# A change to a kernel

A Trainium2 kernel in Tile. Each change is traced through the code before it is run; then its result is given, and at the end why.

## The inputs

From the reference program:

~~~python
D_MODEL = 1024
BATCH = 1
SEQ = 512
DEPTH = 1
HEAD_DIM = 64
H_NSA = 4
H_DIL = 6
H_SB = 6
DIL_PAIRS = ((128, 1), (512, 4), (2048, 16))
N_DIL_GROUPS = len(DIL_PAIRS)
H_PER_DIL = H_DIL // N_DIL_GROUPS
CMP_LEN = 32
CMP_STRIDE = 16
CMP_HIDDEN = 128
SEL_BLOCK = 64
SEL_TOPK = 16
WIN_NSA = 512
Q_BLOCK = 128
D_FF = 4 * D_MODEL
N_SOFTMAX_HEADS = H_NSA + H_DIL
RMS_EPS = 1e-6
NEG_INF = -1e30
FORCE_BONUS = 1e4
NSA_Q_W = H_NSA * HEAD_DIM
NSA_KV_W = 6 * HEAD_DIM
NSA_GATE_W = 3 * H_NSA
DIL_W = 3 * H_DIL * HEAD_DIM
SB_W = 3 * H_SB * HEAD_DIM
D_PROJ = NSA_Q_W + NSA_KV_W + NSA_GATE_W + DIL_W + SB_W
PROJ_SPLITS = (NSA_Q_W, NSA_Q_W + NSA_KV_W, NSA_Q_W + NSA_KV_W + NSA_GATE_W,
               NSA_Q_W + NSA_KV_W + NSA_GATE_W + DIL_W)
D_CAT = (H_NSA + H_PER_DIL + H_SB) * HEAD_DIM
DEPTH_2 = 2
CHUNK = 64
N_MIXERS = 2
RWKV_HEAD = 64
RWKV_HEADS = D_MODEL // RWKV_HEAD
DECAY_LORA = 64
AAA_LORA = 64
MV_LORA = 32
GATE_LORA = 160
GN_EPS = 64e-5
CONV_WIDTH = 31
def setup_inputs(seed=0):
    out = dict(first_inputs(seed))
    for name, value in second_inputs(seed + 1).items():
        if name != "x":
            out[name + "_2"] = value
    return out
def setup_inputs(seed=0):
    import zlib
    import numpy as np
    out = dict(_drawn_inputs(seed))
    spreads = {}
    factors = {'norm_mix': 3.493,
     'qk_gain_nsa': 8.0,
     'qk_gain_dil': 8.0,
     'cmp_pe': 2.995,
     'mem_norm_g_2': 8.0,
     'norm_xattn_g_2': 8.0,
     'rwkv_w1_2': 3.434,
     'rwkv_w2_2': 3.43,
     'rwkv_ln_g_2': 3.316,
     'rwkv_ln_b_2': 8.0,
     'conv_b_in_2': 7.59,
     'conv_dw_b_2': 4.285,
     'conv_ln_g_2': 2.875,
     'conv_ln_b_2': 8.0,
     'conv_b_out_2': 5.16}
    for name, (base, spread) in spreads.items():
        noise = np.random.default_rng([zlib.crc32(name.encode()), seed]).standard_normal(out[name].shape)
        drawn = base * np.exp(spread * noise) if base else spread * noise
        out[name] = jnp.asarray(drawn.astype(out[name].dtype))
    for name, factor in factors.items():
        out[name] = (out[name] * factor).astype(out[name].dtype)
    return out
~~~

## The kernel

This version passes the check below. Parts that the changes do not touch are left out, as marked.

~~~python
import numpy as np
from functools import partial
from contextlib import ExitStack, contextmanager
from itertools import zip_longest
import concourse.bacc as bacc
import concourse.bass as bass
import concourse.tile as tile
from concourse import mybir
from concourse.bass_utils import run_bass_kernel_spmd
F32 = mybir.dt.float32
F32R = mybir.dt.float32r
BF = mybir.dt.bfloat16
# ... lines 13 to 15 left out
PSUM = bass.MemoryType.PSUM
P = 128
S = 512
D = 1024
KT = 8
# ... lines 21 to 163 left out
    def tile(self, shape, dt, **k):
        n = int(np.prod(shape[1:]))
        per = LINE // mybir.dt.size(dt)
        if n % per == 0:
            return self.pool.tile(shape, dt, **k)
        t = self.pool.tile([shape[0], -(-n // per) * per], dt, **k)[:, :n]
        if len(shape) == 2:
            return t
        names = "abc"[:len(shape) - 1]
        return t.rearrange(f"p ({' '.join(names)}) -> p {' '.join(names)}", **dict(zip(names[1:], shape[2:])))
class K:
    def __init__(self, ctx, tc, I, at):
        self.tc, self.nc, self.I, self.at = tc, tc.nc, I, at
# ... lines 177 to 199 left out
        nc, I = self.nc, self.I
# ... lines 201 to 232 left out
    def v(self, name, i=0, rows=slice(0, P)):
        o, n = self.at[name]
        return self.vecs[rows, o + i:o + i + 1]
    def load_x(self):
        self.gain, self.xs = None, []
# ... lines 238 to 240 left out
        for k in range(KT):
            self.x.append(xp.tile([P, S], F32, name=f"x{k}"))
# ... lines 243 to 247 left out
    def psum(self, s, n, name="mm"):
        self.mm = self.pool(s, name=name, bufs=n, space=PSUM)
# ... lines 250 to 298 left out
    def mm3(self, ps, wh, wl, xh, xl, start, stop, skip=False):
        nc = self.nc
        nc.tensor.matmul(ps, wl, xh, start=start, stop=False, skip_group_check=skip)
        nc.tensor.matmul(ps, wh, xl, start=False, stop=False, skip_group_check=skip)
        nc.tensor.matmul(ps, wh, xh, start=False, stop=stop, skip_group_check=skip)
    def lin_fm(self, w, xs, m, n=P, order=None, nt=S, ps=None):
        if ps is None:
            ps = self.mm.tile([P, S], F32, name="ps")[:, :nt]
        wh, wl = w
        last = len(xs) - 1
        for k, (xh, xl) in enumerate(xs):
            kk = order[k] if order else k
            self.mm3(ps, wh[:, kk, m * P:m * P + n], wl[:, kk, m * P:m * P + n], xh, xl, k == 0, k == last)
        return ps
    def lin_outer(self, ws, xs, order=None):
        pss = [self.mm.tile([P, S], F32, name="ps") for _ in range(2 * len(ws))]
        last = len(xs) - 1
        for k, (xh, xl) in enumerate(xs):
            kk = order[k] if order else k
# ... lines 318 to 322 left out
    def lin_tm(self, w, xs, n, outer=False):
        wh, wl = w
        last = len(xs) - 1
        for tiles in [range(4)] if outer else [[i] for i in range(4)]:
            pss = [self.mm.tile([P, S], F32, name="ps")[:, :n] for _ in tiles]
# ... lines 328 to 332 left out
    def rstd_from(self, pool, ps, tag, n=S, eps=1e-6, out=None, scale=1.0, bias="lnh", bufs=1):
# ... lines 334 to 336 left out
        nc.scalar.activation(t, ps, AF.Ln, scale=scale, bias=self.epsc[eps] if eps else 0.0)
        h = tile("_h")
        nc.scalar.activation(h, t, AF.Exp, scale=-0.5, bias=self.epsc[bias])
# ... lines 340 to 348 left out
    def rstd_steps(self, pool, ps, tag, n=S, eps=1e-6, scale=1.0, bias="lnh"):
        nc = self.nc
        t = pool.tile([P, n], F32, name=tag + "_t", bufs=1)
        nc.scalar.activation(t, ps, AF.Ln, scale=scale, bias=self.epsc[eps] if eps else 0.0)
        h = pool.tile([P, n], F32, name=tag + "_h", bufs=1)
        nc.scalar.activation(h, t, AF.Exp, scale=-0.5, bias=self.epsc[bias])
        t = pool.tile([P, n], F32, name=tag + "_t", bufs=1)
        nc.scalar.activation(t, h, AF.Square, scale=2.0)
# ... lines 357 to 373 left out
        self.gain, self.xs, self.acc = gain, [], None
# ... lines 375 to 405 left out
    def rms_end(self, sums, halves=False):
        pool, acc, tags = sums
        self.rstd = out = self.st.tile([P, S], F32, name="rms")
        for c, tag in zip(HALVES if halves else (slice(0, S),), (tags[1][:-2], "g")):
            ps = self.mm.tile([P, S], F32, name="ps")[:, c]
# ... lines 411 to 416 left out
    def tile(self, shape, dt=F32, name=None, bufs=1):
        if name not in self.at:
            self.at[name] = self.n
            self.n += shape[1]
        return self.t[:shape[0], self.at[name]:self.at[name] + shape[1]]
# ... lines 422 to 424 left out
    def tile(self, shape, dt, name):
        i = self.n[name] = self.n.get(name, -1) + 1
        return self.pools[i % len(self.pools)].tile(shape, dt, name=name)
def first_block(ctx, k):
# ... lines 429 to 441 left out
    rcol, gq = small[:, 48:56], small[:, 56:58]
# ... lines 443 to 454 left out
    with ExitStack() as s1:
# ... lines 456 to 461 left out
        xs, xt = [], sq + sk + stk
# ... lines 463 to 475 left out
        def qknorm(ps, gains, outs, scale=1.0):
# ... lines 477 to 481 left out
                ms = k.mm.tile([P, S], F32, name="ps")
# ... lines 483 to 491 left out
        def token_major(b, w=None):
# ... lines 493 to 495 left out
            for i, ps in enumerate(k.lin_tm(w, xs, n, outer=b == 0)):
                if b + i == 0:
                    k.rms_end(sums)
                    psc = k.mm.tile([P, S], F32, name="ps")
# ... lines 500 to 503 left out
                if b == 3:
                    nc.scalar.activation(gate[:, i], ps[:, 128:140], AF.Copy, scale=rcol[:, i:i + 1])
            if b == 3:
                k.tables(nc.scalar.activation(gate, gate, AF.Sigmoid))
        def feature_major(b, w=None):
            rstd = k.rstd
            w = w or k.weights(k.I["w_in_fm"][b], 256, cut=2)
            for m in range(2):
# ... lines 512 to 515 left out
                if f < 6 and m == 0:
                    nc.vector.scalar_tensor_tensor(sq[b], ps, 0.125, rstd, op0=ALU.mult, op1=ALU.mult)
                elif f < 6:
                    nc.vector.tensor_tensor(sk[b], ps, rstd, op=ALU.mult)
# ... lines 520 to 522 left out
                elif f == 8:
                    for j in range(2):
                        r = hs[j]
                        nc.vector.tensor_tensor(stk[j][0:64], ps[r], rstd[r], op=ALU.mult)
# ... lines 527 to 537 left out
        def compress():
# ... lines 539 to 542 left out
            for j in range(2):
                rhs = room("y0h").rearrange("p (l n) -> p l n", n=32)
                o0, _ = k.at[f"pe{j}"]
                src = bass.AP(tensor=stk[j].tensor, offset=stk[j].offset, ap=[list(stk[j].ap[0]), [2, 16], [16, 31]])
                nc.vector.tensor_tensor(rhs[:, :, :31], src,
                                        k.vecs[:, o0:o0 + 16].unsqueeze(2).to_broadcast([P, 16, 31]), op=ALU.add)
# ... lines 549 to 586 left out
            nc.vector.tensor_tensor(s3[:, :, :31], s3[:, :, :31], cm.unsqueeze(2).to_broadcast([P, 16, 31]), op=ALU.subtract)
# ... lines 588 to 593 left out
            nc.vector.tensor_tensor(s3[:, :, :31], s3[:, :, :31], cl.unsqueeze(2).to_broadcast([P, 16, 31]), op=ALU.mult)
            yield sc, vc
        def stick_breaking(pr):
            ap = sbp
            o = op.tile([P, S], F32, name="o")
            for h in range(2):
                r = hs[h]
                vcol = slice((2 * pr + h) * 64, (2 * pr + h) * 64 + 64)
                spl = []
                for j in (3, 2, 1, 0):
# ... lines 604 to 609 left out
                    nc.scalar.activation(t[:, :n], t[:, :n], AF.Exp, scale=-1.0)
# ... lines 611 to 616 left out
                    spl.append((j, g, gh))
                    for jj, gg, ggh in spl:
# ... lines 619 to 622 left out
                        if m > P:
                            nc.tensor.matmul(z[:, off:n], c["r_" + wt], gg, start=False, stop=False, skip_group_check=True)
                            nc.tensor.matmul(z[:, off:n], c["r_" + wt], ggh, start=False, stop=last, skip_group_check=True)
                        else:
                            nc.tensor.matmul(z[:, off:n], c[wt], gg, start=False, stop=last, skip_group_check=True)
                    a = ap.tile([P, S], F32, name="sb_a")
                    nc.scalar.activation(a[:, :n], z[:, :n], AF.Exp)
                    nc.tensor.matmul(o[r, j * P:], V[:, j, vcol], a[:, :n], start=(j == 3), stop=(j == 0), skip_group_check=True)
# ... lines 631 to 638 left out
        k.psum(sps, 4)
# ... lines 640 to 642 left out
        mem_ = mem_begin(k, mp, xp, tp, rcol[:, 4:6])
# ... lines 644 to 648 left out
        wkv = [e(sm, name=n, bufs=2, side="right") for n in ("wr", "wh")]
# ... lines 650 to 661 left out
        mem = mem_.send(lambda: sp.tile([P, S], F32, name="s"))
        k.wr, k.wh = wkv
        units = mem_kv(k, *mem)
        for _ in range(EARLY_UNITS):
            next(units)(lambda: k.mm.tile([P, S], F32, name="ps"), lambda: tp.tile([P, S], F32, name="sq_qk", bufs=1)[:, :256], lo_on=nc.gpsimd)
# ... lines 667 to 669 left out
    def pair(srcs, dsts, o, vs, start, stop):
        for src, dst, copy in zip(srcs, dsts, (nc.scalar.copy, nc.vector.tensor_copy)):
            last = copy(dst, src)
        for h in range(2):
            i = nc.tensor.matmul(o[hs[h]], vs[h], dsts[h], start=start, stop=stop, skip_group_check=True)
# ... lines 675 to 677 left out
    def transpose_pv(probs, o, vsl, starts, stop):
        js = sorted({j for _, j in probs[0]}, reverse=True)
        for j in js:
# ... lines 681 to 683 left out
            for h in range(2):
                pt = sp.tile([P, S], F32, name="s")
                for i in qs:
                    nc.tensor.transpose(pt[:, (i - lo) * P:(i - lo) * P + P], probs[h][i, j], c["ident"])
                pts.append(pt[:, :n * P])
                dst.append(ap.tile([P, S], F32, name="pts", bufs=4)[:, :n * P])
            pair(pts, dst, o[:, lo * P:(lo + n) * P], [V[:, j, v] for v in vsl],
                 starts and j == js[0], stop and j == js[-1])
    for pr in range(2):
        o = op.tile([P, S], F32, name="o")
        pts, dst = [], []
        for hh in range(2):
            pt = sp.tile([P, S], F32, name="s")
            for i in range(4):
                nc.tensor.transpose(pt[:31, i * P:i * P + P], sc[:, 2 * pr + hh, i, :31], c["ident"])
            pts.append(pt[:31])
            dst.append(ap.tile([P, S], F32, name="p3", bufs=4)[:31])
        pair(pts, dst, o, [vc, vc], True, True)
        for br in range(2):
# ... lines 703 to 722 left out
            transpose_pv(probs, o, [slice(vo, vo + 64)] * 2, False, br == 1)
# ... lines 724 to 726 left out
    pr_ = [[{}, {}] for _ in range(3)]
    for hh in range(2):
        for i in range(4):
# ... lines 730 to 732 left out
            for g in range(3):
# ... lines 734 to 743 left out
                zs.append((z, lo, nb))
            nc.vector.tensor_reduce(nm[:, 3:4], nm[:, 0:3], axis=AX.X, op=ALU.max, negate=True)
            ps_ = []
            for g in range(3):
# ... lines 748 to 750 left out
                ps_.append(p)
            nc.vector.tensor_reduce(l[:, 3:4], l[:, 0:3], axis=AX.X, op=ALU.add)
            nc.vector.reciprocal(l[:, 3:4], l[:, 3:4])
            for g in range(3):
                z, lo, nb = zs[g]
                nc.vector.tensor_scalar(ps_[g], ps_[g], l[:, 3:4], None, op0=ALU.mult)
                for b in range(nb):
                    pr_[g][hh][i, lo + b] = ps_[g][:, b * P:b * P + P]
    for g in (2, 0, 1):
        vo = [512 + (2 * g + hh) * 64 for hh in range(2)]
# ... lines 761 to 767 stand in the diff
    so = ExitStack()
    k.wpool(so, side="right")
    yr = e(so, name="fb_yr", bufs=1, side="right")
    for m in range(KT):
        nc.sync.dma_start(k.x[m], k.I["x"][m])
    for i in range(3):
        t = yr.tile([P, S], F32, name="yt", bufs=2)
        nc.sync.dma_start(t, ysc[i])
# ... lines 776 to 778 left out
        ps = k.lin_fm(w, [ys[i] for i in (3, 4, 5, 0, 1)], 0, ps=fl.tile([P, S], F32, name="fl"))
        nc.vector.tensor_tensor(k.x[m], ps, k.x[m], op=ALU.add)
    w = k.weights(k.I["w_outt"], D)
    st.close()
    s0.close()
    with ExitStack() as s1:
        k.psum(s1, 8)
# ... lines 786 to 796 left out
def residual(k, blocks, xs, order=None, bias=None, outer=False, gain=None, halves=False):
# ... lines 798 to 800 left out
    for b in range(4):
        w = k.weights(blocks[b], 256)
        if outer and b == 0:
            pss = k.lin_outer([w], xs, order)
        for m in range(2):
# ... lines 806 to 812 left out
            ps = pss[i] if outer and b == 0 else k.lin_fm(w, xs, m, order=order)
# ... lines 814 to 819 left out
def mlp(k):
    nc, tc = k.nc, k.tc
    with ExitStack() as s1:
        hp = [k.pool(s1, name=f"ml_h{i}", bufs=1) for i in range(2)]
        tp = k.pool(s1, name="ml_t", bufs=2)
        xs, sums = k.normed("norm_mlp")
        for ch in range(4):
            hid = []
            for b in range(4):
                w = k.weights(k.I["w_up"][ch * 4 + b], 256)
                pss = [k.lin_fm(w, xs, m) for m in range(2)]
                if ch + b == 0:
                    rstd = k.rms_end(sums)
                for m, ps in enumerate(pss):
                    t = tp.tile([P, S], F32, name="h_t")
                    nc.vector.scalar_tensor_tensor(t, ps, 0.0, rstd, op0=ALU.max, op1=ALU.mult)
                    f = 2 * b + m
                    nc.scalar.activation(t, t, AF.Square)
                    hid.append(k.split(hp[ch % 2], t, f"hid{f}"))
            residual(k, k.I["w_down"][ch * 4:ch * 4 + 4], hid, outer=True, gain="" if ch == 3 else None, halves=ch == 3)
        k.rms_end(k.squares(tp, "h_t"), True)
def mem_begin(k, xp, qp, tp, rcol):
    nc, xs, acc = k.nc, [], None
    for i in range(KT):
        t = xp.tile([P, 256], F32, name="mem", bufs=2)
        nc.sync.dma_start(t, k.I["mem"][i])
        xs.append(k.split(xp, t, f"mg{i}", gain=k.v("mem_norm", i), shape=[P, 256]))
        q = qp.tile([P, S], F32, name="rms_t", bufs=2)[:, :256]
        nc.scalar.activation(q, t, AF.Square)
        if acc is not None:
            a, q = q, q if i < KT - 1 else xp.tile([P, 256], F32, name="mem", bufs=2)
            nc.vector.tensor_tensor(q, acc, a, op=ALU.add)
        acc = q
    bank = yield
    ps = bank()
    nc.tensor.matmul(ps[:, :256], k.c["ones_d"], acc, start=True, stop=True)
    rstd = k.rstd_from(tp, ps[:, :256], "qkn", 256, out=xp.tile([P, 256], F32, name="mem", bufs=2))
    psc = bank()
    for i in range(2):
        nc.tensor.transpose(psc[:, i * P:i * P + P], rstd[:, i * P:i * P + P], k.c["ident"])
    nc.vector.tensor_copy(rcol, psc.rearrange("p (i q) -> p i q", q=P)[:, :2, 0])
    yield xs, rstd, rcol
def mem_kv(k, xs, rstd, rcol):
    nc, tc = k.nc, k.tc
    KB = 2
    k.kmem = tc.dram_tile([2, KT, P, 256], F32, name="kmem")
    k.vmem = tc.dram_tile([2, 2, P, D], F32, name="vmem")
    def unit(l, b, bank, out, **on):
        ps = bank()
        pss = [ps[:, :256], ps[:, 256:]]
        for kk in range(0, KT, KB):
            wh, wl = k.weights(k.I[f"xkv{l}"][b][:, kk * 256:(kk + KB) * 256], 256, **on)
            for j, ps in enumerate(pss):
                c = slice(j * P, j * P + P)
                for i in range(KB):
                    st, sp = kk + i + j == 0, j == 1 and kk + i == KT - 1
                    xh, xl = xs[kk + i]
                    if b < 4:
                        k.mm3(ps, wh[:, i, c], wl[:, i, c], xh, xl, st, sp, True)
                    else:
                        k.mm3(ps, xh[:, c], xl[:, c], wh[:, i], wl[:, i], st, sp, True)
        for j, ps in enumerate(pss):
            t = out()
            if b < 4:
                nc.vector.tensor_tensor(t, ps, rstd, op=ALU.mult)
                nc.sync.dma_start(k.kmem[l, 2 * b + j], t)
            else:
                nc.scalar.activation(t, ps, AF.Copy, scale=rcol[:, j:j + 1])
                nc.sync.dma_start(k.vmem[l, j, :, (b - 4) * 256:(b - 3) * 256], t)
    for l in range(2):
        for b in range(8):
            yield partial(unit, l, b)
def xattn(k, l):
    nc, tc, c = k.nc, k.tc, k.c
    with ExitStack() as s1:
        op = k.pool(s1, name="xa_o", bufs=1)
        os = []
        with ExitStack() as s2:
            k.psum(s2, 3)
            sp = k.pool(s2, name="xa_s", bufs=5, space=PSUM)
            kvp = k.pool(s2, name="xa_kv", bufs=1)
            lp = k.pool(s2, name="xa_l", bufs=2)
            xs, sums = k.normed(f"norm_xattn{l}")
            qp = k.pool(s2, name="xa_q", bufs=2)
            def query(h):
                w = k.ahead.pop(0) if k.ahead else k.weights(k.I[f"xq{l}"][h], 256, lo_on=nc.gpsimd if h == 1 else None)
                bank = (lambda: sp.tile([P, S], F32, name="xpt", tag="xpt", bufs=2)) if h == 1 else lambda: None
                return [k.lin_fm(w, xs, m, ps=bank()) for m in range(2)]
            def scaled(pss):
                q = []
                for m, ps in enumerate(pss):
                    t = k.xg.tile([P, S], F32, name="rms_t", bufs=2)
                    nc.vector.scalar_tensor_tensor(t, ps, 0.0625, rstd, op0=ALU.mult, op1=ALU.mult)
                    q.append(k.split(qp, t, f"q{m}"))
                return q
            def memory():
                km, vh, vl = [], kvp.tile([P, 2, D], F32R, name="vmh"), kvp.tile([P, 2, D], F32R, name="vml")
                for i in range(KT):
                    t = lp.tile([P, 256], F32, name="xkm")
                    nc.sync.dma_start(t, k.kmem[l, i])
                    km.append(k.split(kvp, t, f"km{i}", shape=[P, 256]))
                for j in range(2):
                    for d in range(4):
                        cs = slice(d * 256, d * 256 + 256)
                        t = lp.tile([P, 256], F32, name="xkm")
                        nc.sync.dma_start(t, k.vmem[l, j, :, cs])
# ... lines 926 to 929 left out
            rstd = k.rms_end(sums)
# ... lines 931 to 934 left out
            for h in range(4):
# ... lines 936 to 938 left out
                nm = qp.tile([P, 8], F32, name="xnm")
                l_ = nm[:, 4:]
                pt = [sp.tile([P, S], F32, name="xpt", tag="xpt", bufs=2) for _ in range(2)]
                for i in range(4):
                    z = sp.tile([P, 256], F32, name="xz", tag="xz", bufs=2)
                    t = slice(i * P, i * P + P)
# ... lines 945 to 948 left out
                    p = qp.tile([P, 256], F32, name="xp")
# ... lines 950 to 952 left out
                    for m in range(2):
                        nc.tensor.transpose(pt[m][:, t], p[:, m * P:m * P + P], c["ident"])
                pp = [k.split(qp, pt[m], f"xpp{m}", bufs=1) for m in range(2)]
                for d in range(2):
                    o = sp.tile([P, S], F32, name="xo", tag="xo", bufs=1)
                    cs = slice(h * 256 + d * P, h * 256 + d * P + P)
                    for m in range(2):
                        k.mm3(o, vh[:, m, cs], vl[:, m, cs], pp[m][0], pp[m][1], m == 0, m == 1)
                    os.append(k.split(op, o, f"xo{2 * h + d}"))
        k.psum(s1, 8)
        residual(k, k.I[f"xo{l}"], os, outer=True, gain=f"norm_ffn{l}")
def ffn(k, l):
    nc, tc = k.nc, k.tc
    with ExitStack() as s1:
        k.psum(s1, 8)
        hp = k.pool(s1, name="ff_h", bufs=1)
        tp = k.pool(s1, name="ff_t", bufs=2)
        xs, sums = k.normed(f"norm_ffn{l}")
        us = [[tp.tile([P, S + 2], F32, name=f"u{m}_{i}", bufs=1) for i in range(2)] for m in range(2)]
# ... lines 972 to 975 left out
        for nk in (8, 8, 6):
            hid = []
            for i in range(nk):
                w = k.weights(k.I[f"ffn_in{l}"][f], 256)
                cv = []
                pss = [k.lin_fm(w, xs, m) for m in range(2)]
                if f == 0:
                    rstd = k.rms_end(sums)
                for m, ps in enumerate(pss):
                    u = us[m][f % 2]
                    d = lambda j: k.v(f"ffn_dw{l}", f * 6 + m * 3 + j)
                    nc.vector.tensor_tensor(u[:, 2:], ps, rstd, op=ALU.mult)
                    t = tp.tile([P, S], F32, name=f"cv{m}")
                    nc.scalar.activation(t, u[:, 2:], AF.Copy, scale=d(2))
                    nc.vector.scalar_tensor_tensor(t, u[:, 1:S + 1], d(1), t, op0=ALU.mult, op1=ALU.add)
                    nc.vector.scalar_tensor_tensor(t, u[:, 0:S], d(0), t, op0=ALU.mult, op1=ALU.add)
                    cv.append(t)
# ... lines 993 to 996 left out
                hid.append(k.split(hp, cv[1], f"hid{i}"))
# ... lines 998 to 1002 left out
def conformer(k):
# ... lines 1004 to 1006 left out
    with ExitStack() as s1:
        k.psum(s1, 8)
# ... lines 1009 to 1018 left out
        with ExitStack() as s2:
            tp = k.pool(s2, name="cf_t", bufs=2)
            xs, sums_ = k.normed("norm_mix1")
            rstd = None
# ... lines 1023 to 1026 left out
            def inputs(m):
                nonlocal rstd
# ... lines 1029 to 1031 left out
                if m == 0:
                    rstd = k.rms_end(sums_)
                return ps, psv
            def gated(m, ps, psv):
                dg = tp.tile([P, NS * 4, 32], F32, name="dg")
                nc.vector.tensor_tensor(dg, mask.unsqueeze(1).to_broadcast([P, NS * 4, 32]),
                                        rows[:, m].unsqueeze(2).to_broadcast([P, NS * 4, 32]), op=ALU.mult)
                sg = tp.tile([P, S], F32, name="sg_t")
                nc.vector.tensor_tensor(sg, ps, rstd, op=ALU.mult)
# ... lines 1041 to 1044 left out
                nc.vector.tensor_tensor(t, psv, rstd, op=ALU.mult)
# ... lines 1046 to 1052 left out
            def convolved(m, u, ut, dg):
                ps = k.mm.tile([P, S], F32, name="ps")
                for s in range(NS):
                    for g in range(4):
                        nc.tensor.matmul(ps[32 * g:32 * g + 32], dg[:, 4 * s + g], ut[:, g, 4 * s:4 * s + S],
                                         start=s == 0, stop=s == NS - 1, skip_group_check=True)
                o, n = conv[m], 4 * NS
                nc.scalar.activation(o, u[:, n:n + S], AF.Identity, scale=rate(m, n), bias=k.v("conv_dw_b", m))
# ... lines 1061 to 1063 left out
            def summed(m):
                o = conv[m]
                if m == 0:
                    ps = k.mm.tile([P, S], F32, name="ps")
# ... lines 1068 to 1085 left out
            sums = [k.mm.tile([P, S], F32, name="ps") for _ in range(2)]
# ... lines 1087 to 1094 left out
        rs = k.rstd_from(tp, var, "cln", eps=1e-5)
# ... lines 1096 to 1098 left out
        for m in range(KT):
            t = tp.tile([P, S], F32, name="cy", bufs=3)
            nc.gpsimd.tensor_tensor(conv[m], conv[m], mean, op=ALU.subtract)
            nc.vector.scalar_tensor_tensor(t, conv[m], k.v("conv_ln_g", m), rs, op0=ALU.mult, op1=ALU.mult)
# ... lines 1103 to 1105 left out
            ys.append(k.split(tp, t, f"cys{m}"))
        residual(k, k.I["conv_out"], ys, bias="conv_b_out", outer=True, gain="norm_xattn1")
def final(k, out):
    nc = k.nc
    with ExitStack() as s1:
        k.psum(s1, 2)
        tp = k.pool(s1, name="fin", bufs=1)
        pool, acc, _ = k.squares() if k.acc else k.rms_begin(k.x, tp)
        fo = tp.tile([P, KT, S], F32, name="fo")
        rstd = k.st.tile([P, S], F32, name="rms")
        for i in (3, 4, 5):
            nc.scalar.activation(k.x[i], k.x[i], AF.Copy, scale=k.v("final_norm", i))
        for h, c in enumerate(HALVES):
            ps = k.mm.tile([P, S], F32, name="ps")[:, :S // 2]
            nc.tensor.matmul(ps, k.c["ones_d"], acc[:, c], start=True, stop=True)
            k.rstd_from(tp, ps, f"r{h}", n=S // 2, out=rstd[:, c])
            lo = 0
            for n in (3, 3, 2):
                for i in range(lo, lo + n):
                    if lo == 3:
                        nc.gpsimd.tensor_tensor(fo[:, i, c], k.x[i][:, c], rstd[:, c], op=ALU.mult)
                    else:
                        nc.vector.scalar_tensor_tensor(fo[:, i, c], k.x[i][:, c], k.v("final_norm", i), rstd[:, c],
# ... lines 1129 to 1132 left out
HALVES = (slice(0, S // 2), slice(S // 2, S))
NCH = 8
DEC = float(np.exp(-0.5))
def rwkv(k):
    nc, tc, c = k.nc, k.tc, k.c
    scr = tc.dram_tile([KT, P, 6, S], F32, name="rk_scr")
    vs = ExitStack()
    with ExitStack() as s1:
        k.psum(s1, 6)
# ... lines 1142 to 1144 left out
        o0, _ = k.at["mu0"]
# ... lines 1146 to 1161 left out
        rstd = k.rstd
# ... lines 1163 to 1166 left out
        def mix(i, pool, first=False):
            out, last = [], []
            for m in range(KT):
                t = tp.tile([P, S], F32, name="mx")
                if first:
                    with tc.issue_after(last[m - 2].ins) if m > 1 else ExitStack():
                        nc.vector.scalar_tensor_tensor(h[m][:, 1:], k.x[m], k.v("norm_mix0", m), rstd, op0=ALU.mult, op1=ALU.mult)
                    nc.scalar.activation(t, h[m][:, 0:S], AF.Copy, scale=k.v(f"mu{i}", m))
# ... lines 1175 to 1177 left out
                last.append(stt)
                out.append(k.split(pool, t, f"mx{m}"))
# ... lines 1180 to 1184 left out
        def big(i, nm, j, pool, first=()):
            xs = mix(i, pool, first)
            yield
            pss, third = [], None
            if first:
# ... lines 1190 to 1193 left out
                pss = k.lin_outer(first, xs)
            for b in range(4):
                w = third if b == 2 and third else k.weights(k.I[nm][b], 256) if 2 * b >= len(pss) else None
                for m in range(2):
                    ps = k.lin_fm(w, xs, m) if w else pss[2 * b + m]
# ... lines 1199 to 1201 left out
        low, high = slice(0, 64), slice(64, P)
        def lora(j, pool):
            xs = mix(1 if j == 0 else 4, pool)
            w = k.weights(k.I["r_w1" if j == 0 else "r_a1"], P, lo_on=nc.gpsimd if j == 0 else None)
            w2 = k.stacked(k.I["r_w2" if j == 0 else "r_a2"], D, high)
# ... lines 1207 to 1211 left out
            nc.scalar.activation(la, ps, AF.Tanh if j == 0 else AF.Copy)
            nc.scalar.copy(lh, la)
            nc.vector.tensor_tensor(ll[low], la[low], lh[low].bitcast(F32), op=ALU.subtract)
            for m in range(KT):
                ps = k.mm.tile([P, S], F32, name="ps")
                ms = slice(m * P, m * P + P)
# ... lines 1218 to 1229 left out
        def gates(pool):
            xs = mix(5, pool)
            w = k.weights(k.I["r_g1"], 256)
            hi, lo = k.stacked(k.I["r_g2"], D, slice(32, 64))
# ... lines 1234 to 1237 left out
            ps = k.lin_fm(w, xs, 1, 96, ps=k.mm.tile([P, S], F32, name="ps")[:96])
# ... lines 1239 to 1244 left out
            for m in range(KT):
                ps = k.mm.tile([P, S], F32, name="ps")
                ms = slice(m * P, m * P + P)
                k.mm3(ps, hi[:, ms], lo[:, ms], gh, gl, True, False)
                nc.tensor.matmul(ps, hi[:96, D + m * P:D + m * P + P], g3, start=False, stop=True)
# ... lines 1250 to 1252 left out
        done = lambda gen: list(gen)
        done(big(2, "r_w_k", 2, mp, first))
        xend()
        vp = k.pool(vs, name="rk_v", bufs=1, side="right")
        vh = k.pool(vs, name="rk_vh", bufs=2, side="right")
        vr = k.pool(vs, name="rk_vr", bufs=1, side="right")
# ... lines 1259 to 1265 left out
        xs = mix(3, vp)
        k.wh, k.wr = vh, vr
        half = lambda b, q: k.weights(k.I["r_w_v"][b][:, q * D:q * D + D], 256)
# ... lines 1269 to 1271 left out
    def values(psum):
        for b in range(4):
            pss = [psum() for _ in range(2)]
            for q in range(2):
                wh, wl = ahead.pop(0) if ahead else half(b, q)
                for m, ps in enumerate(pss):
                    for kk in range(4):
                        ms = slice(m * P, m * P + P)
                        xh, xl = xs[4 * q + kk]
                        k.mm3(ps, wh[:, kk, ms], wl[:, kk, ms], xh, xl, q + kk == 0, q == 1 and kk == 3)
                    if q == 0:
                        yield
            for m, ps in enumerate(pss):
                t = vp.tile([P, S], F32, name="ev")
                (nc.scalar.copy if m else nc.vector.tensor_copy)(t, ps)
                nc.sync.dma_start(scr[2 * b + m, :, 4], t)
                yield
    rwkv_core(k, scr, values, vs, xsp)
def rwkv_core(k, scr, filler, vstack, xsp):
    nc, tc, c = k.nc, k.tc, k.c
    I32, I16 = mybir.dt.int32, mybir.dt.int16
    hs = (slice(0, 64), slice(64, P))
    v3 = lambda t: t.rearrange("p (a b) -> p a b", b=64)
    zscr = tc.dram_tile([KT, P, S], F32, name="rk_z")
    with ExitStack() as s1, ExitStack() as s2:
        hA = k.pool(s1, name="rc_ha", bufs=2)
# ... lines 1298 to 1301 left out
        mm = k.pool(s1, name="rc_mm", bufs=1, space=PSUM)
        pt = k.pool(s1, name="rc_pt", bufs=2, space=PSUM)
        pc = k.pool(s1, name="rc_pc", bufs=1, space=PSUM)
        py = k.pool(s1, name="rc_py", bufs=2, space=PSUM)
# ... lines 1306 to 1318 left out
        Z_ = [[cp.tile([P, 4, 64], BF, name=f"Z{l}_{i}") for l in range(5)] for i in range(4)]
        over = lambda t: t.unsqueeze(1).to_broadcast([P, 4, 64])
# ... lines 1321 to 1327 left out
        def load(p):
            pg = pp.tile([P, 4, S], F32, name="pg")
            nc.sync.dma_start(pg, scr[p, :, 0:4])
            return pg
        def prep(p, pg):
            cs, av, kv, rv = [pg[:, j] for j in range(4)]
            e1 = e1s[p % 2]
            nc.scalar.activation(e1[:, :, 1:], v3(cs), AF.Exp, scale=-DEC)
            kk = ep.tile([P, S], F32, name="kk")
            nc.scalar.activation(kk, kv, AF.Copy, scale=k.v("r_k_k", p))
            yield
            sq = ep.tile([P, S], F32, name="q0")
            nc.scalar.activation(sq, kk, AF.Square)
            e3 = cs
            nc.scalar.activation(e3, cs, AF.Exp, scale=DEC)
            AR = later["h"].tile([P, NCH, 2, 64], F32, name="AR", bufs=2) if p // 2 == 2 else \
                pp.tile([P, NCH, 2, 64], F32, name="AR", bufs=4)
            nc.gpsimd.tensor_tensor(AR[:, :, 1], v3(rv), e1[:, :, 1:], op=ALU.mult)
            yield
            ps = mm.tile([P, S], F32, name="ps")
            nc.tensor.matmul(ps, c["ones64"], sq, start=True, stop=True)
            yield
            n2 = sq
            nc.vector.tensor_scalar(n2, ps, 1e-24, None, op0=ALU.max)
            yield
            rs = k.rstd_steps(ep, n2, "q", eps=0.0, scale=2.0 ** 30, bias="lnk")
            next(rs)
            yield
            y = next(rs)
            nc.vector.tensor_tensor(kk, kk, y, op=ALU.mult)
            yield
            nc.gpsimd.tensor_tensor(AR[:, :, 0], v3(kk), e1[:, :, 0:64], op=ALU.mult)
            t = ep.tile([P, S], F32, name="q0")
            nc.vector.tensor_tensor(t, kk, av, op=ALU.mult)
# ... lines 1362 to 1371 left out
            pl = hA.tile([P, NCH], F32, name="pl", bufs=6)
# ... lines 1373 to 1375 left out
        later = {}
        def kept(g, shape, name, n):
            return later["h"].tile(shape, F32, name=name, bufs=n) if g % 3 == 2 else hA.tile(shape, F32, name=name, bufs=2 * n)
        mark = {}
        def noted(e, i):
            mark[e] = i
            return i
        def unit(g, ops, pr):
# ... lines 1384 to 1390 left out
            def psum():
                return pt.tile([P, 4, P], F32, name=f"pt{par}")
# ... lines 1393 to 1396 left out
            x, y = psum(), psum()
# ... lines 1398 to 1405 left out
            noted("d", nc.vector.tensor_tensor(KM, y, mrw.unsqueeze(1).to_broadcast([P, 4, P]), op=ALU.mult))
# ... lines 1407 to 1410 left out
            nc.gpsimd.tensor_tensor(half.rearrange("p c a b -> p c (a b)"), half.rearrange("p c a b -> p c (a b)"),
                                    pl[:, 4 * hf:4 * hf + 4].unsqueeze(2).to_broadcast([P, 4, P]), op=ALU.mult)
            def prod(lhs, rhs, beside=None):
                o = four(psum())
# ... lines 1415 to 1433 left out
            for l in range(5):
# ... lines 1435 to 1437 left out
                if l == 0:
                    T = Z[0]
                    o = four(psum())
# ... lines 1441 to 1449 left out
            o = four(psum())
# ... lines 1451 to 1457 left out
            GX, YK = values(g)
            o = four(psum())
            T = keep(prod(Tt, Z5, beside=(o, V, KM[:, :, 64:])))
            nc.scalar.copy(YK[pr][:, hf * 256:hf * 256 + 256].rearrange("p (u d) -> p u d", u=4), o)
            yield
            o = halves(psum())
# ... lines 1464 to 1472 left out
            T2t = hA.tile([P, 4, 64], F32, name="T2t", bufs=4)
            noted("d", nc.vector.scalar_tensor_tensor(T2t, z, -1.0, Tt, op0=ALU.mult, op1=ALU.subtract))
            return AR, RB, BT, T2t, pl
        def units(*args):
            gens, out = [unit(*a) for a in args], [None] * len(args)
# ... lines 1478 to 1485 left out
        def chain(hf, us, GX, yps):
            nonlocal S_
            for u in range(4):
# ... lines 1489 to 1494 left out
                if ch:
# ... lines 1496 to 1499 left out
                    G = hA.tile([P, 2, 64], F32, name="G")
                    a = nc.vector.tensor_tensor(G, gp, GX[:, 0, u], op=ALU.add)
                    if ch < NCH - 1:
                        nxt = hA.tile([P, 2, 64], F32, name="SP")
# ... lines 1504 to 1509 left out
                U = hA.tile([P, 2, 64], F32, name="U")
                a = nc.scalar.copy(U, up)
                yield i, a
                if ch < NCH - 1:
                    for pr, j, r in heads:
                        i = nc.tensor.matmul(xp[r, pr], us[pr][2][r, u], U[r, pr], start=True, stop=True)
                    S_ = hA.tile([P, 2, 64], F32, name="S")
                    a = nc.vector.tensor_tensor(S_, xp, nxt, op=ALU.add)
                for pr, j, r in heads:
                    i = nc.tensor.matmul(out(pr, j), U[r, pr], us[pr][1][r, u], start=not ch, stop=True)
                yield i, a
        def post(p, yps, yk):
            qp, psum = later["q"], lambda: mm.tile([P, S], F32, name="ps")
            if p == KT - 1:
                qp, psum = tail["pool"], lambda: py.tile([P, S], F32, name="y")
            bg = qp.tile([P, 3, S], F32, name="bg")
            nc.sync.dma_start(bg, scr[p, :, 3:6])
            bo, vv, gt = [bg[:, j] for j in range(3)]
            y = qp.tile([P, S], F32, name="y", bufs=2 if p < KT - 1 else 1)
            nc.vector.tensor_tensor(y, yps, yk, op=ALU.add)
            yield
            d = psum()
            i = nc.tensor.matmul(d, c["ctr64"], y, start=True, stop=True)
            yield i,
            nc.scalar.copy(y, d)
            q = qp.tile([P, S], F32, name="q")
            nc.scalar.activation(q, y, AF.Square)
            yield
            ps = psum()
# ... lines 1539 to 1542 left out
            ps = psum()
            i = nc.tensor.matmul(ps, c["blk64"], q, start=True, stop=True)
            yield i,
            rs = k.rstd_steps(qp, ps, "o", eps=64e-5)
            next(rs)
            yield
            rs = next(rs)
            yield
            nc.vector.scalar_tensor_tensor(y, y, k.v("r_ln_g", p), rs, op0=ALU.mult, op1=ALU.mult)
            nc.vector.scalar_tensor_tensor(y, y, k.v("r_ln_b", p), bo, op0=ALU.add, op1=ALU.add)
            (nc.gpsimd if p < 6 else nc.vector).tensor_tensor(y, gt, y, op=ALU.mult)
            if p < 6:
                nc.sync.dma_start(zscr[p], y)
            else:
                tail[p] = k.split(tail["pool"], y, f"zs{p}")
        S_ = None
        tail = {}
        vs, yks = {}, {}
        def values(g):
            q = g // 2
            if q not in yks:
                yks[q] = [later["h"].tile([P, S], F32, name="YK", bufs=4) if q else hA.tile([P, S], F32, name="YK", bufs=2)
                          for _ in range(2)]
            if g not in vs:
                vs[g] = kept(g, [P, 2, 4, 2, 64], "GX", 1)
            return vs[g], yks[q]
        def output_begin(s):
            k.wpool(s, raw=1)
            zp = k.pool(s, name="rk_z", bufs=1)
            tail["pool"] = zp
            tail["part"] = part = []
            zs = []
            for m in range(6):
                z = zp.tile([P, S], F32, name="z", bufs=2)
                nc.sync.dma_start(z, zscr[m])
                zs.append(k.split(zp, z, f"zs{m}"))
            for b in range(4):
                wh, wl = k.weights(k.I["r_w_o"][b], 256)
                if b == 3:
                    tail["w"] = k.weights(k.I["r_w_ot"], D)
                for m in range(2):
                    ps = pt.tile([P, 4, P], F32, name=f"pt{m}").rearrange("p a b -> p (a b)")
                    o = zp.tile([P, S], F32, name=f"part{2 * b + m}")
                    nc.sync.dma_start(o, xsp[2 * b + m])
                    for i, (xh, xl) in enumerate(zs):
                        ms = slice(m * P, m * P + P)
# ... lines 1589 to 1591 left out
                    part.append(o)
        def output_end():
            zs, part, w = [tail[6], tail[7]], tail["part"], tail["w"]
            vstack.close()
            k.load_x()
            k.lin_ = ExitStack()
            k.wpool(k.lin_, raw=1, side="right")
            with k.queued([k.last_load]):
                k.ahead = [k.weights(k.I["xq0"][0], 256, lo_on=nc.gpsimd)]
# ... lines 1601 to 1607 stand in the diff
            for _ in range(n):
                if running:
                    g, gen = running.pop(0)
                    try:
                        next(gen)
                        running.append((g, gen))
                    except StopIteration as e:
                        ready[g] = e.value
        def aside(n=1):
            for _ in range(n):
                if side:
                    with k.queued(mark.values()):
                        try:
                            next(side[0])
                        except StopIteration:
                            side.pop(0)
        def behind(i, gen, n):
            with k.queued(i):
                for _ in range(n):
                    next(gen, None)
        def operands(q):
            pgs, ops = [load(2 * q + i) for i in range(2)], []
            for _ in range(3):
                yield
            for i in range(2):
                ops.append((yield from prep(2 * q + i, pgs[i])))
            quads[q] = ops
        def begin(g):
            while g // 2 not in quads:
                aside()
            running.append((g, units(*[(g, quads[g // 2][i], i) for i in range(2)])))
        side.append(operands(0))
        begin(0)
        begin(1)
        side.append(operands(1))
        for _ in filler(lambda: py.tile([P, S], F32, name="y")):
            for _ in range(3):
                advance()
                aside()
        vstack.close()
        later["h"] = k.pool(vstack, name="rc_hb", bufs=4, side="right")
        later["q"] = k.pool(vstack, name="rc_q", bufs=1, side="right")
        for g in range(KT):
            q, hf = g // 2, g % 2
            while g not in ready:
                advance()
                aside()
            if g + 2 < KT:
                begin(g + 2)
            if hf and q < 2:
                side.append(operands(q + 2))
            if g == KT - 1:
                while side:
                    aside()
                s2.close()
                out = output_begin(s2)
                next(out)
            if hf == 0:
                yps = [py.tile([P, S], F32, name="y") for _ in range(2)]
            n = 0
            hops = chain(hf, ready[g], vs[g], yps)
            while True:
                with tc.high_priority(PRI):
                    i = next(hops, None)
                if i is None:
                    break
                n += 1
                for _ in range(STEPS * n // 12 - STEPS * (n - 1) // 12):
                    advance()
                    aside()
                if g == KT - 1:
                    behind(i[:1], out, TAIL[0])
            if hf == 1:
                for i in range(2):
                    side.append(post(2 * q + i, yps[i], yks[q][i]))
                    next(side[-1])
        for pair in zip_longest(*side):
            for i in pair:
                if i is not None:
                    behind(i, out, TAIL[1])
        for _ in out:
            pass
        output_end()
        s2.close()
def build(tc, I, O, at, parts=("first", "rwkv", "x0", "f0", "conf", "x1", "f1", "final")):
    with ExitStack() as ctx:
# ... lines 1694 to 1697 left out
        if "first" not in parts:
            with tc.tile_pool(name="ctmp", bufs=1) as tp, tc.tile_pool(name="cps", bufs=1, space=PSUM) as k.mm:
                k.load_x()
                list(k.constants(tp, ("a", "b")))
# ... lines 1702 to 1714 left out
def kernel(**inputs):
    arrays, at = host(inputs)
    nc = bacc.Bacc("TRN2", target_bir_lowering=False, num_devices=1)
    I = {n: nc.dram_tensor(n, a.shape, F32, kind="ExternalInput").ap() for n, a in arrays.items()}
# ... lines 1719 to 1722 left out
    return np.ascontiguousarray(np.asarray(r.results[0]["out"]).reshape(D, S).T[None])
~~~

## The check

Each version is built for the chip and then run in the instruction-level simulator with its race detector on. The run must end, and the outputs must be finite and agree with the reference within bounds. A version can fail by a data race, a semaphore race, a deadlock, NaN or inf, wrong values, a read of memory that it has not written, or a refusal by the build. The simulator fills memory that was never written with NaN and refuses most reads of bytes that still belong to an earlier tile. Tile gives a tile its slot at its first write; tiles of one tag take their slots in the order in which the code first writes them, while other ready work may be reordered; a deadlock over slots is found when the kernel is built. The race detector takes semaphore waits and drains, with what follows from them, as order. Queue order serves between TensorE's matmuls and transposes, except in the row-tile case below; on another engine it does not order a compute instruction's write after an earlier compute instruction's read, whatever the distance. It also counts as data races, when nothing orders them, two engines on one PSUM bank and 32-partition quadrant, reads included; two matmuls from different row tiles of one tiling mode into one bank and quadrant; and two Pool instructions in which different Q7 cores both read or both write the same 16 partitions, the cores being counted from each operand's start partition. A wait on an engine's compute instruction covers its earlier compute instructions. Most reads of SBUF or PSUM bytes last written under another tensor's name are refused, padding included.

## Change 1, to the kernel above

~~~diff
--- before.py
+++ after.py
@@ -761,7 +761,7 @@
         transpose_pv(pr_[g], o, [slice(v, v + 64) for v in vo], g == 2, g == 1)
     finish(o, 2)
     xkv = e(sm, name="fb_kv", bufs=2, side="right")
-    for unit in units:
+    for unit in list(units)[:6]:
         unit(lambda: fl.tile([P, S], F32, name="fl"), lambda: xkv.tile([P, 256], F32, name="kvt"))
     sm.close()
     k.load_x()
@@ -1601,7 +1601,7 @@
             for m in range(KT):
                 ps = k.lin_fm(w, zs, m, ps=pt.tile([P, 4, P], F32, name=f"pt{m % 2}").rearrange("p a b -> p (a b)"))
                 nc.vector.tensor_tensor(k.x[m], ps, part[m], op=ALU.add)
-        PRI, STEPS = 50, 24
+        PRI, STEPS = 50, 18
         TAIL = (1, 6)
         quads, running, ready, side = {}, [], {}, []
         def advance(n=1):
~~~

### Trace

1. The diff, hunk by hunk.
   - Hunk 1: `for unit in units:` becomes `for unit in list(units)[:6]:`. It touches how many memory key/value units run in the first block, hence the PSUM tag `fl`, the SBUF tag `kvt`, and the DRAM tiles `k.kmem` and `k.vmem`.
   - Hunk 2: `STEPS` goes from 24 to 18. It touches the number of `advance()`/`aside()` calls between hops of `chain` in `rwkv_core`.

2. How many units exist? `mem_kv` ends with `for l in range(2): for b in range(8): yield partial(unit, l, b)`, which gives 16 units. `for _ in range(EARLY_UNITS): next(units)(...)` consumes some of them first, and the value of `EARLY_UNITS` is on a line left out. Lines 667 to 669 and others are also left out and could draw further units. After them, `list(units)` holds 16 − EARLY_UNITS − (any others), and the slice keeps the first 6. The slice has no effect only if at most 6 remain, meaning at least 10 were consumed earlier.

3. Is consuming 10 or more earlier plausible from the printed lines? The early call uses `k.mm.tile` banks and an output tile `sq_qk` with `lo_on=nc.gpsimd`, inside the first block's scope, to fill a gap before the attention. The name says a few early units. The remaining loop gets its own pool, `xkv = e(sm, name="fb_kv", bufs=2, side="right")`, and `fl` banks. Units taken during attention would need a call such as `next(units)` in lines 703 to 743, in `finish`, or in 684 to 726, all partly left out. The printed call sites are two. The exact count is not shown, so this remains open in number; the change drops 10 − EARLY_UNITS units whenever that is positive.

4. Which units go when some are dropped? The order is l=0, b=0..7, then l=1, b=0..7. The last ones are l=1 with b from 4 to 7, writing `k.vmem[l, j, :, (b - 4) * 256:(b - 3) * 256]`. With EARLY_UNITS = 2, units 2 to 7 run, all of l=0 is done, and all of l=1 is missing. With EARLY_UNITS = 4, units 4 to 9 run and l=1 lacks b=2..7.

5. Who reads the missing bytes? `xattn(k, 1)` runs `nc.sync.dma_start(t, k.kmem[l, i])` for i in 0..7 and `nc.sync.dma_start(t, k.vmem[l, j, :, cs])` for all four d. Both are DRAM tiles made by `tc.dram_tile([2, KT, P, 256], ...)` and `tc.dram_tile([2, 2, P, D], ...)`. No other printed line writes `kmem` or `vmem`. With b=7 of l=1 dropped, `vmem[1, j, :, 768:1024]` is read unwritten. The memory is filled with NaN when it was never written. `km` splits and `vh`/`vl` then carry NaN into the matmuls. The first thing met is the read of never-written memory, and NaN follows from it.

6. Could an earlier tile of the DRAM space supply those bytes? `rk_scr` and `rk_z` are separate `dram_tile` allocations under other names. Either path is a refused read, not a pass.

7. Does hunk 1 break anything sooner? Fewer `fl` and `kvt` writes only shorten rotation; `sm.close()` follows with fewer releases to wait on. The weights prefetch `k.weights` is called in `unit` only when it runs, so no tile is left half-used. `list(units)` only builds partials: the generator body emits nothing per yield except the two `dram_tile` calls, already made at the first `next`. Closed.

8. Hunk 2: the steps per hop are `STEPS * n // 12 - STEPS * (n - 1) // 12`. With 24 this is 2 each. With 18: n=1 gives 1, n=2 gives 3−1=2, n=3 gives 4−3=1, n=12 gives 18−16=2, 18 over twelve hops. Is any unit left unfinished? `while g not in ready: advance(); aside()` finishes the group before its chain, and `while side: aside()` drains sides before `output_begin`. `begin` also loops `while g // 2 not in quads: aside()`.

9. Does slower progress deadlock slots? `post` sides queue later relative to chains: at g+2, `py` tiles `y` (2 buffers) are written by the chain's `yps`, and their reader `nc.vector.tensor_tensor(y, yps, yk, op=ALU.add)` is emitted before the first yield by `next(side[-1])`. So the readers are placed at once. `AR` bufs of 4 per two quads, `pl` bufs 6 and `YK` bufs 4 depend on group order, which `ready` still gates. Closed on the printed lines.

10. Weighing: hunk 2 only shifts interleaving. Hunk 1 leaves part of layer 1's `kmem`/`vmem` unwritten unless ten units ran earlier, and `xattn` for l=1 reads all of it. The forecast is a read of never-written DRAM, with a remaining chance that `EARLY_UNITS` is at least 10 and nothing is dropped.

Verdict before the run: it reads memory that it has not written, or goes out of bounds (chance of passing: 9 in 100).

### Result

The version produced NaN or inf.

~~~text
NonfiniteError: kmem_1988 has 32768 nan elements, 100%
~~~

## Why change 1 failed

Another version passed the same check. Against the failing version (the hunks that bear on the fault; 4 others are left out):

~~~diff
--- before.py
+++ after.py
@@ -761,7 +761,7 @@
         transpose_pv(pr_[g], o, [slice(v, v + 64) for v in vo], g == 2, g == 1)
     finish(o, 2)
     xkv = e(sm, name="fb_kv", bufs=2, side="right")
-    for unit in list(units)[:6]:
+    for unit in units:
         unit(lambda: fl.tile([P, S], F32, name="fl"), lambda: xkv.tile([P, 256], F32, name="kvt"))
     sm.close()
     k.load_x()
@@ -886,9 +886,56 @@
             else:
                 nc.scalar.activation(t, ps, AF.Copy, scale=rcol[:, j:j + 1])
                 nc.sync.dma_start(k.vmem[l, j, :, (b - 4) * 256:(b - 3) * 256], t)
-    for l in range(2):
-        for b in range(8):
-            yield partial(unit, l, b)
+    k.mem_rs = tc.dram_tile([2, P, 256], F32, name="mem_rs")
+    nc.sync.dma_start(k.mem_rs[0], rstd)
+    nc.sync.dma_start(k.mem_rs[1, :, 0:2], rcol)
+    for b in range(8):
+        yield partial(unit, 0, b)
+def mem_late(k, pool, bank):
+    nc = k.nc
+    xs = []
+    for i in range(KT):
+        t = pool.tile([P, 256], F32, name=f"mg{i}")
+        nc.sync.dma_start(t, k.I["mem"][i])
+        xs.append(t)
+    rs = pool.tile([P, 256], F32, name="mrs")
+    nc.sync.dma_start(rs, k.mem_rs[0])
+    rc = pool.tile([P, 2], F32, name="mrc")
+    nc.sync.dma_start(rc, k.mem_rs[1, :, 0:2])
+    ws = {}
+    def load(b, h):
+        if b < 8:
+            t = ws[b, h] = pool.tile([P, 4, 256], F32, name=f"mw{h}", bufs=1)
+            nc.sync.dma_start(t.rearrange("p a b -> p (a b)"), k.I["xkv1"][b][:, h * D:h * D + D])
+    load(0, 0)
+    load(0, 1)
+    yield
+    for i in range(KT):
+        nc.gpsimd.tensor_scalar(xs[i], xs[i], k.v("mem_norm", i), None, op0=ALU.mult)
+    yield
+    for b in range(8):
+        ps = bank()
+        pss = [ps[:, :256], ps[:, 256:]]
+        for h in range(2):
+            w = ws[b, h]
+            for j in range(2):
+                c = slice(j * P, j * P + P)
+                for i in range(4):
+                    kk = 4 * h + i
+                    a, x = (w[:, i, c], xs[kk]) if b < 4 else (xs[kk][:, c], w[:, i])
+                    nc.tensor.matmul(pss[j], a, x, start=kk == 0 and j == 0, stop=kk == KT - 1, skip_group_check=True)
+                    if i % 2:
+                        yield
+            load(b + 1, h)
+        t = pool.tile([P, 2, 256], F32, name="mkv")
+        if b < 4:
+            nc.vector.tensor_tensor(t, ps.rearrange("p (j n) -> p j n", j=2), rs.unsqueeze(1).to_broadcast([P, 2, 256]), op=ALU.mult)
+            nc.sync.dma_start(k.kmem[1, 2 * b:2 * b + 2].rearrange("j p n -> p j n"), t)
+        else:
+            for j in range(2):
+                nc.scalar.activation(t[:, j], pss[j], AF.Copy, scale=rc[:, j:j + 1])
+            nc.sync.dma_start(k.vmem[1, :, :, (b - 4) * 256:(b - 3) * 256].rearrange("j p n -> p j n"), t)
+        yield
 def xattn(k, l):
     nc, tc, c = k.nc, k.tc, k.c
     with ExitStack() as s1:
@@ -1647,6 +1694,7 @@
         vstack.close()
         later["h"] = k.pool(vstack, name="rc_hb", bufs=4, side="right")
         later["q"] = k.pool(vstack, name="rc_q", bufs=1, side="right")
+        extra = mem_late(k, k.pool(vstack, name="rc_mem", bufs=1, side="right"), lambda: mm.tile([P, S], F32, name="ps"))
         for g in range(KT):
             q, hf = g // 2, g % 2
             while g not in ready:
@@ -1657,6 +1705,8 @@
             if hf and q < 2:
                 side.append(operands(q + 2))
             if g == KT - 1:
+                for _ in extra:
+                    pass
                 while side:
                     aside()
                 s2.close()
@@ -1675,6 +1725,7 @@
                 for _ in range(STEPS * n // 12 - STEPS * (n - 1) // 12):
                     advance()
                     aside()
+                behind(mark.values(), extra, EXTRA)
                 if g == KT - 1:
                     behind(i[:1], out, TAIL[0])
             if hf == 1:
~~~

`mem_kv` yields 16 units: layer 0's eight, then layer 1's. `next(units)` takes `EARLY_UNITS` of them; the count is not printed. `for unit in list(units)[:6]:` runs six more and drops the rest, so with fewer than ten taken earlier, layer 1 is incomplete.

In `xattn(k, 1)`, `nc.sync.dma_start(t, k.kmem[l, i])` reads [P, 256] slices, 128 × 256 = 32768 elements, which is the message's count at 100%. Each `kmem` unit writes two whole slices, so one entirely unwritten slice fits a dropped unit. The message names no index; `k.kmem[1, 0]`, the first read, is likely, which would mean that at most two units ran early.

The rule comes from the check's text and the message: never-written memory holds NaN.

The passing version runs every remaining unit, limits `mem_kv` to `partial(unit, 0, b)`, and has `mem_late` write layer 1's `kmem` and `vmem`. It starts `extra = mem_late(...)`, steps it with `behind(mark.values(), extra, EXTRA)` and drains it with `for _ in extra:`. That cures the missing producer rather than hiding it.

A run on a chip would go wrong too: by the code, layer 1 would attend to whatever DRAM held (not run).

The trace in hindsight. The real cause was reached; the reported form was not. Steps 4 and 5 decided it: dropped layer 1 units, read whole by `xattn`. The forecast put the unwritten read as the failure with NaN following, but the message is a nonfinite report on that read. Step 6 is false in "Either path is a refused read": the read was not refused as never-written memory; the check reported its 32768 NaN elements. Step 5's example, `vmem[1, j, :, 768:1024]`, was not what the message named; `kmem` was. The result settles step 3's doubt: fewer than ten units ran early. That step rested on the unprinted `EARLY_UNITS`. Step 8 on `STEPS` stands in arithmetic, and the message does not contradict step 9; the value of `STEPS` in the passing version is not printed, since four of its hunks are left out.

To carry over. When a change cuts short a generator whose items each write a slice of a DRAM tile, list the slices that remain unwritten and match them against every later read of that tile.
